# A change to a kernel

A Trainium2 kernel in raw Bass. Each change is traced through the code before it is run; then its result is given, and at the end why.

## The inputs

From the reference program:

~~~python
D_MODEL = 2048
BATCH = 1
SEQ = 256
DEPTH = 1
BW = D_MODEL // 4
N_BRANCH = 3
HG_HEADS = 4
HG_DIM = BW // HG_HEADS
HG_CHUNK = 16
S5_GROUP = 16
S5_GROUPS = BW // S5_GROUP
S5_STATE = 64
DT_MIN = 0.001
DT_MAX = 0.1
SB_HEADS = 4
SB_DIM = BW // SB_HEADS
SB_BLOCK = 128
D_FF = 256 * ((8 * D_MODEL // 3 + 255) // 256)
CONV_W = 3
EPS = 1e-6
IN_COLS = 8 * BW + N_BRANCH * D_MODEL
kernel_name = "hybrid_hgrn2_s5_stickbreak_block"
_drawn_inputs = setup_inputs
def setup_inputs(seed: int = 0) -> dict:
    key = jax.random.key(seed)
    ks = jax.random.split(key, 24)
    f32 = jnp.float32
    nrm = lambda k, shape, s: jax.random.normal(k, shape, f32) * s
    gain = lambda k, shape: 1.0 + 0.02 * jax.random.normal(k, shape, f32)
    return {
        "x": nrm(ks[0], (BATCH, SEQ, D_MODEL), 1.0),
        "w_in": nrm(ks[1], (DEPTH, D_MODEL, IN_COLS), D_MODEL ** -0.5),
        "norm_mix_g": gain(ks[2], (DEPTH, D_MODEL)),
        "hg_lb_logits": nrm(ks[3], (DEPTH, BW), 0.1),
        "hg_norm_g": gain(ks[4], (DEPTH, BW)),
        "s5_a_re": -0.5 + nrm(ks[5], (DEPTH, S5_GROUPS, S5_STATE), 0.01),
        "s5_a_im": math.pi * jnp.arange(S5_STATE, dtype=f32) + nrm(ks[6], (DEPTH, S5_GROUPS, S5_STATE), 0.01),
        "s5_b_re": nrm(ks[7], (DEPTH, S5_GROUPS, S5_STATE, S5_GROUP), (2 * S5_GROUP) ** -0.5),
        "s5_b_im": nrm(ks[8], (DEPTH, S5_GROUPS, S5_STATE, S5_GROUP), (2 * S5_GROUP) ** -0.5),
        "s5_c_re": nrm(ks[9], (DEPTH, S5_GROUPS, S5_GROUP, S5_STATE), (2 * S5_STATE) ** -0.5),
        "s5_c_im": nrm(ks[10], (DEPTH, S5_GROUPS, S5_GROUP, S5_STATE), (2 * S5_STATE) ** -0.5),
        "s5_d": nrm(ks[11], (DEPTH, BW), 1.0),
        "s5_log_dt": jax.random.uniform(ks[12], (DEPTH, S5_GROUPS), f32, math.log(DT_MIN), math.log(DT_MAX)),
        "s5_w_glu": nrm(ks[13], (DEPTH, BW, 2 * BW), BW ** -0.5),
        "sb_q_g": gain(ks[14], (DEPTH, SB_DIM)),
        "sb_k_g": gain(ks[15], (DEPTH, SB_DIM)),
        "w_branch": nrm(ks[16], (DEPTH, N_BRANCH, BW, D_MODEL), BW ** -0.5),
        "w_out": nrm(ks[17], (DEPTH, D_MODEL, D_MODEL), D_MODEL ** -0.5),
        "norm_ffn_g": gain(ks[18], (DEPTH, D_MODEL)),
        "w_up": nrm(ks[19], (DEPTH, D_MODEL, 2 * D_FF), D_MODEL ** -0.5),
        "conv_w": nrm(ks[20], (DEPTH, CONV_W, 2 * D_FF), CONV_W ** -0.5),
        "w_down": nrm(ks[21], (DEPTH, D_FF, D_MODEL), D_FF ** -0.5),
    }
def setup_inputs(seed=0):
    import zlib
    import numpy as np
    out = dict(_drawn_inputs(seed))
    spreads = {}
    factors = {'norm_mix_g': 3.145,
     'hg_norm_g': 8.0,
     's5_a_re': 64.0,
     's5_a_im': 45.656,
     's5_b_re': 64.0,
     's5_b_im': 63.28,
     's5_c_re': 63.4,
     's5_c_im': 64.0,
     's5_log_dt': 46.64,
     'sb_q_g': 24.622,
     'sb_k_g': 26.676,
     'norm_ffn_g': 11.202}
    for name, (base, spread) in spreads.items():
        noise = np.random.default_rng([zlib.crc32(name.encode()), seed]).standard_normal(out[name].shape)
        drawn = base * np.exp(spread * noise) if base else spread * noise
        out[name] = __import__('jax').numpy.asarray(drawn.astype(out[name].dtype))
    for name, factor in factors.items():
        out[name] = (out[name] * factor).astype(out[name].dtype)
    return out
~~~

## The kernel

This version passes the check below. Parts that the changes do not touch are left out, as marked.

~~~python
import math
from contextlib import ExitStack
import concourse.bass as bass
from concourse import mybir
F32 = mybir.dt.float32
F32R = mybir.dt.float32r
I32 = mybir.dt.int32
U8 = mybir.dt.uint8
ALU = mybir.AluOpType
ACT = mybir.ActivationFunctionType
P = 128
D_MODEL = 2048
SEQ = 256
BW = D_MODEL // 4
HEADS = BW // P
D_FF = 256 * ((8 * D_MODEL // 3 + 255) // 256)
KT = D_MODEL // P
FT = D_FF // P
CT = BW // P
N_BRANCH = 3
S5_GROUPS, S5_STATE, S5_CH = 32, 64, 16
ST = S5_GROUPS * S5_STATE // P
EPS = 1e-6
LEVELS = 8
HG_F, HG_Q, HG_I, HG_G, S5_U, SB_Q, SB_K, SB_V = range(8)
RING = 4
PIECE = 8
BANKS = 4
DOWN_PIECES = [PIECE] * (FT // PIECE) + [FT % PIECE]
IN_TILES = 8 * CT + N_BRANCH * KT
GLU_TILES = 2 * CT
BR_TILES = N_BRANCH * KT
OUT_TILES = KT
UP_TILES = 2 * FT
DOWN_TILES = KT
GLU_T = IN_TILES
BR_T = GLU_T + GLU_TILES
OUT_T = BR_T + BR_TILES
UP_T = OUT_T + OUT_TILES
DOWN_T = UP_T + UP_TILES
GLU_P = 2 * IN_TILES
BR_P = GLU_P + GLU_TILES // 2
OUT_P = BR_P + 2 * KT
UP_P = OUT_P + 2 * OUT_TILES
DOWN_P = UP_P + 2 * UP_TILES
assert all(x % RING == 0 for x in (GLU_P, BR_P, OUT_P, UP_P, DOWN_P, GLU_T, BR_T, OUT_T, UP_T, DOWN_T))
PRODUCTS = (["norm1", "s5_bT"] + ["lev0", "lev1", "hg_vT"] + [f"lev{k}" for k in range(2, LEVELS + 1)]
            + ["hg_o", "hg_ss", "q_ss", "k_ss", "sb_vT", "z0", "z1", "within0", "within1", "sb_o"]
            + ["bu0", "bu1", "bu2", "s5_y0", "bu3", "bu4", "s5_y1", "bu5", "bu6", "s5_y2", "bu7", "s5_y3", "norm2"])
M = {name: m for m, name in enumerate(PRODUCTS)}
AT = {"norm1": 6, "s5_bT": 8, "hg_vT": 14, "hg_o": 29, "hg_ss": 30, "q_ss": 34, "k_ss": 34, "sb_vT": 35,
# ... lines 52 to 55 left out
TABLE_AT = [42, 47, 54, 60]
HEAD_ORDER = [("x", 0), ("w", 0), ("x", 1), ("w", 1), ("x", 2), ("x", 3), ("w", 2), ("w", 3)]
MAGIC = 12582912.0
LN2 = math.log(2.0)
LN2_HI = 0.693359375
COARSE = 3072.0
TWO_PI = 6.283185307179586
TWO_PI_HI = 6.28125
BELOW_PI = 3.1415925
def layer(nc, xT, w_in, w_glu, w_br, w_out, w_up, w_down, norm_mix, norm_ffn, hg_gain, s5_small, s5_b, s5_c,
          s5_skip, sb_gain, conv, out):
    ctx = ExitStack()
    with ctx:
        def sb(name, shape, dt=F32, scope=None):
            return (scope or ctx).enter_context(nc.sbuf_tensor(name, shape, dt))
# ... lines 71 to 74 left out
        ones = sb("ones", [P, P])
        eye = sb("eye", [P, P])
        upper = sb("upper", [P, P])
        lower = sb("lower", [P, P])
# ... lines 79 to 83 left out
        skip_s5 = sb("skip_s5", [P, CT])
        half_pi = sb("half_pi", [P, 1])
        taps = sb("taps", [P, UP_TILES, 3])
        rstd = sb("rstd", [P, SEQ])
# ... lines 88 to 122 left out
        def group(g):
            return proj0[:, g, :, :] if g < 5 else proj1[:, g - 5, :, :]
        def proj(n):
            return group(n // CT)[:, n % CT, :] if n < 8 * CT else gates[:, n - 8 * CT, :]
        def flat(x):
            return x.rearrange("p a b -> p (a b)")
        T = [tmp[:, i, :] for i in range(7)]
        T4 = [t.rearrange("p (c t) -> p c t", c=4) for t in T]
        T2 = [tmp[:, i, :].rearrange("p (s t) -> p s t", t=P) for i in range(7)]
        bank = [ctx.enter_context(nc.psum_tensor(f"bank{b}", [P, 512], F32)) for b in range(BANKS)]
        pair = [ctx.enter_context(nc.psum_tensor(f"pair{b}", [P, 1024], F32)) for b in range(2)]
        def product(name):
            return pair[M[name] % 2]
        sems = {}
        def S(name):
            if name not in sems:
                sems[name] = ctx.enter_context(nc.semaphore(name))
            return sems[name]
        raw_landed = [S(f"raw_landed{s}") for s in range(RING)]
        hi_ready, lo_ready, piece_used = S("hi_ready"), S("lo_ready"), S("piece_used")
# ... lines 143 to 145 left out
        counts = {}
        def link(eng, ins, name):
            counts[name] = counts.get(name, 0) + 1
            ins.then_inc(S(name), 1)
            eng.wait_ge(S(name), counts[name])
        def wait_product(eng, name):
            eng.wait_ge(product_done, M[name] + 1)
        def taken(ins, name):
            return ins.then_inc(pair_taken[M[name] % 2], 1)
        def wait_taken(eng, name):
            eng.wait_ge(pair_taken[M[name] % 2], M[name] // 2 + 1)
        block = ctx.enter_context(nc.Block())
        @block.sync
        def _(sp):
            def load(p, c, src, width=PIECE * P):
                if not (isinstance(p, int) and p < RING):
                    sp.wait_ge(lo_ready, p - (RING - 1))
                sp.dma_start(raw[c % RING][:, 0:width], src).then_inc(raw_landed[c % RING], 16)
# ... lines 164 to 198 left out
        def _(pe):
            def piece(b, p, c, blocks, rhs, first, last):
                if p is not None:
                    pe.wait_ge(lo_ready, p + 1)
                w, l = w_hi[c % RING], w_lo[c % RING]
                for n, k in enumerate(blocks):
                    a = rhs(n)
                    pe.matmul(bank[b][:, :], w[:, k * P:(k + 1) * P], a.rearrange("p a t -> p (a t)"),
                              start=first and n == 0, stop=False, skip_group_check=True)
                    mm = pe.matmul(bank[b][:, 0:SEQ], l[:, k * P:(k + 1) * P], a[:, 0, :],
                                   start=False, stop=last and n == len(blocks) - 1, skip_group_check=True)
                return mm
            def bank_free(n):
                if not (isinstance(n, int) and n < BANKS):
                    pe.wait_ge(tile_summed, n - (BANKS - 1))
            def start_product(name):
                m = M[name]
                if m >= 2:
                    pe.wait_ge(pair_taken[m % 2], m // 2)
                return product(name)
            def fp32_product(name, ops):
                out_ = start_product(name)
                for (p0, p1, c0, c1), lhsT, rhs, start, stop in ops:
                    mm = pe.matmul(out_[p0:p1, c0:c1], lhsT, rhs, start=start, stop=stop, skip_group_check=True)
                mm.then_inc(product_done, 1)
            def transposes(name, blocks):
                out_ = start_product(name)
                for i, b in enumerate(blocks):
                    mm = pe.transpose(out_[:, i * P:(i + 1) * P], b, eye[:, :])
                mm.then_inc(product_done, 1)
            def level(k):
                if k == 0:
                    pe.wait_ge(S("hg_k"), 1)
                    pe.wait_ge(tile_scaled, CT * (HG_Q + 1))
                    ops = [((0, P, (4 * b + h) * P, (4 * b + h + 1) * P), T4[2][:, h, b * P:(b + 1) * P],
                            group(HG_Q)[:, h, b * P:(b + 1) * P], True, True) for b in range(2) for h in range(HEADS)]
                else:
                    pe.wait_ge(S("hg_factors"), 2 * k)
                    W = T4[4 + k % 2]
                    if k < LEVELS:
                        ops = [((0, P, (4 * b + h) * P, (4 * b + h + 1) * P), W[:, h, b * P:(b + 1) * P],
                                W[:, h, b * P:(b + 1) * P], True, True) for b in range(2) for h in range(HEADS)]
                    else:
                        ops = [((0, P, h * P, (h + 1) * P), W[:, h, 0:P], W[:, h, P:SEQ], True, True) for h in range(HEADS)]
                fp32_product(f"lev{k}", ops)
            def mixers(n):
                if n == AT["norm1"]:
                    pe.wait_ge(S("x_sq_sum"), 4)
                    fp32_product("norm1", [((0, P, 0, SEQ), ones[:, :], squares[:, 0, :], True, True)])
                if n == AT["s5_bT"]:
                    pe.wait_ge(S("s5_bb"), 4)
# ... lines 250 to 256 left out
                if n == AT["hg_o"]:
# ... lines 258 to 261 left out
                    for h in range(HEADS):
                        ops += [((0, P, h * SEQ, h * SEQ + P), v[:, h, :], T2[6][:, h, :], True, True),
                                ((0, P, h * SEQ + P, (h + 1) * SEQ), v[:, h, :], T2[0][:, h, :], True, False),
                                ((0, P, h * SEQ + P, (h + 1) * SEQ), v[:, 4 + h, :], T2[6][:, 4 + h, :], False, True)]
                    fp32_product("hg_o", ops)
                for name, sem, src in (("hg_ss", None, T[1]), ("q_ss", "q_sq", T[0]), ("k_ss", "k_sq", T[1])):
                    if n == AT[name]:
                        if sem:
                            pe.wait_ge(S(sem), 1)
                        else:
                            wait_taken(pe, "hg_o")
                        fp32_product(name, [((0, P, c * 512, (c + 1) * 512), ones[:, :], src[:, c * 512:(c + 1) * 512], True, True)
                                            for c in range(2)])
                if n == AT["sb_vT"]:
                    pe.wait_ge(tile_scaled, CT * (SB_V + 1))
                    transposes("sb_vT", [group(SB_V)[:, h, b * P:(b + 1) * P] for b in range(2) for h in range(HEADS)])
                for hh in range(2):
                    if n == AT[f"z{hh}"]:
                        pe.wait_ge(S("q_normed"), 1)
                        pe.wait_ge(S("k_normed"), 1)
                        q, k = group(SB_Q), group(SB_K)
                        fp32_product(f"z{hh}", [((0, P, i * SEQ, (i + 1) * SEQ), k[:, 2 * hh + i, 0:P], q[:, 2 * hh + i, :], True, True)
                                                for i in range(2)]
                                     + [((0, P, 512 + i * P, 512 + (i + 1) * P), k[:, 2 * hh + i, P:SEQ], q[:, 2 * hh + i, P:SEQ], True, True)
                                        for i in range(2)])
                    if n == AT[f"within{hh}"]:
# ... lines 288 to 290 left out
                        for i in range(2):
                            ops += [((0, P, i * SEQ, (i + 1) * SEQ), lower[:, :], sp_[:, i * SEQ:(i + 1) * SEQ], True, False),
                                    ((0, P, i * SEQ + P, (i + 1) * SEQ), ones[:, :], sp_[:, 512 + i * P:512 + (i + 1) * P], False, True)]
                        for i in range(2):
                            ops += [((0, P, 512 + i * P, 512 + (i + 1) * P), lower[:, :], sp_[:, 512 + i * P:512 + (i + 1) * P], True, True)]
                        fp32_product(f"within{hh}", ops)
                if n == AT["sb_o"]:
# ... lines 298 to 302 left out
                    for h in range(HEADS):
                        at = 768 * (h // 2)
                        i = h % 2
                        ops += [((0, P, h * SEQ, (h + 1) * SEQ), v[:, h, :], w[:, at + i * SEQ:at + (i + 1) * SEQ], True, False),
                                ((0, P, h * SEQ + P, (h + 1) * SEQ), v[:, 4 + h, :], w[:, at + 512 + i * P:at + 512 + (i + 1) * P], False, True)]
                    fp32_product("sb_o", ops)
                for k in range(8):
                    if n == AT[f"bu{k}"]:
# ... lines 311 to 314 left out
                        for i in range(2):
                            for r in range(2):
                                s = 2 * k + i
                                rows = slice(32 * (s % 4), 32 * (s % 4) + 32)
                                ops.append(((0, P, (2 * i + r) * SEQ, (2 * i + r + 1) * SEQ), s5_bT[rows, r, s // 4, :],
                                            group(S5_U)[rows, s // 4, :], True, True))
                        fp32_product(f"bu{k}", ops)
                for c in range(CT):
# ... lines 323 to 327 left out
            def a_in_block(n, k):
                if n == 0:
                    pe.wait_ge(S("a_in_lo"), k + 1)
                return a_in[:, k, :, :]
            for n in range(IN_TILES):
                bank_free(n)
# ... lines 334 to 338 left out
            for m in range(CT):
                for i in range(2):
                    n = GLU_T + 2 * m + i
                    bank_free(n)
                    mm = piece(n % BANKS, GLU_P + m if i == 0 else None, GLU_P + m, range(CT * i, CT * (i + 1)),
                               lambda k: glu_in[:, k, :, :], True, True)
                    mm.then_inc(piece_used if i else S("glu_first"), 1)
            pe.wait_ge(S("o_split"), 2)
            def branch_tile(i, j):
                t = 3 * j
                for b, (c, lo, src) in enumerate(((0, 0, o_hg), (0, CT, o_sb), (1, 0, o_s5))):
                    n = i * (3 * RING) + (BR_T + t + b)
                    bank_free(n)
                    if b == 2:
                        pe.wait_ge(S("o_s5_lo"), CT)
                    mm = piece((t + b) % BANKS, i * (2 * RING) + (BR_P + 2 * j + c) if b != 1 else None, 2 * j + c,
                               range(lo, lo + CT), lambda k: src[:, k, :, :], True, True)
                    mm.then_inc(S("br_first") if b == 0 else piece_used, 1)
            with pe.Fori(0, KT // RING) as i:
                for j in range(RING):
                    branch_tile(i, j)
            def after(sem, j, k, src):
                if j == 0:
                    pe.wait_ge(S(sem), k + 1)
                return src[:, k, :, :]
            with pe.Fori(0, OUT_TILES // BANKS) as i:
                for j in range(BANKS):
# ... lines 366 to 370 left out
            def up_body(i):
                for j in range(BANKS):
                    bank_free(i * BANKS + (UP_T + j))
                    for h in range(2):
                        mm = piece(j, i * (2 * BANKS) + (UP_P + 2 * j + h), 2 * j + h, range(PIECE),
                                   lambda k: after("h2_lo", j if isinstance(i, int) else 1, PIECE * h + k, h2), h == 0, h == 1)
                        mm.then_inc(piece_used, 1)
                    if isinstance(i, int) and j == 0:
                        pe.wait_ge(S("x1_sq_sum"), KT)
                        fp32_product("norm2", [((0, P, 0, SEQ), ones[:, :], root[:, :], True, True)])
            up_body(0)
            with pe.Fori(1, UP_TILES // BANKS) as i:
# ... lines 383 to 396 left out
        HG_FF, HG_QQ, HG_II, HG_GG, UU, SQ, SK = (group(g) for g in (HG_F, HG_Q, HG_I, HG_G, S5_U, SB_Q, SB_K))
        Z = tmp[:, 0:2, :].rearrange("p a b -> p (a b)")[:, 0:1536]
        LOG1P = tmp[:, 2:4, :].rearrange("p a b -> p (a b)")[:, 0:1536]
        SOFTP = tmp[:, 4:6, :].rearrange("p a b -> p (a b)")[:, 0:1536]
        def halves(x, h):
            v = x.rearrange("p c (n r t) -> p (c n) r t", r=2, t=h)
            return v[:, :, 0, :], v[:, :, 1, :]
        def bc(x, shape):
            return x.broadcast_to(shape)
        def s5_tables(g):
            return (T4[2], T4[3]) if g % 2 == 0 else (T4[0], T4[1])
        def s5_slice(k):
            return slice(2 * (k % 2), 2 * (k % 2) + 2)
        SIDX = {n: i for i, n in enumerate(("dt", "mag", "theta", "turns", "turns_lo", "r", "cos", "sin", "t1", "t2", "t3", "zr", "zi"))}
        def s5v(name):
            return s5_t[:, SIDX[name], :]
        @block.scalar
        def _(act_e):
            def hi(i, per, p0, blocks=PIECE):
                p, s = i * per + p0, p0 % RING
                act_e.wait_ge(raw_landed[s], i * (16 * per // RING) + 16 * (p0 // RING + 1))
                if not (isinstance(p, int) and p < RING):
                    act_e.wait_ge(piece_used, p - (RING - 1))
                act_e.activation(w_hi[s][:, 0:blocks * P], raw[s][:, 0:blocks * P], ACT.Copy).then_inc(hi_ready, 1)
            def copy_half(n, j, done, value):
                act_e.wait_ge(done, value)
                if not (isinstance(n, int) and n < 2):
                    act_e.wait_ge(tile_summed, n - 1)
                act_e.activation(half[j % 2][:, :], bank[j % BANKS][:, SEQ:2 * SEQ], ACT.Copy).then_inc(half_copied, 1)
            def run(name, out_, in_, func, **kw):
                link(act_e, act_e.activation(out_, in_, func, **kw), name)
            def rough_root(name, y, v):
                act_e.wait_ge(S(name + "_var"), 1)
                run(name + "_root", y, v, ACT.Ln)
                run(name + "_root", y, y, ACT.Exp, scale=-0.5)
            def sigmoid_gates(b):
                act_e.wait_ge(tile_scaled, 8 * CT + 4 * (b + 1))
                g = flat(gates[:, 4 * b:4 * b + 4, :])
                act_e.activation(g, g, ACT.Sigmoid).then_inc(S("gate_ready"), 1)
            def mixers(n):
                if n == 4:
                    act_e.wait_ge(S("s5_r"), 1)
                    run("s5_sin", s5v("sin"), s5v("r"), ACT.Sin)
                    run("s5_absr", s5v("t2"), s5v("r"), ACT.Abs)
                    run("s5_cos", s5v("cos"), s5v("t2"), ACT.Sin, scale=-1.0, bias=half_pi[:, 0:1])
                    c_im = s5_cT[:, 1, :, :, :].rearrange("p s a c -> p (s a c)")
                    run("s5_cT_signed", c_im, c_im, ACT.Copy, scale=-1.0)
# ... lines 444 to 458 left out
                for k in range(1, LEVELS + 1):
                    if n == AT[f"lev{k}"]:
# ... lines 461 to 467 left out
                        W = halves(T4[4 + k % 2], 2 ** (k - 1))
# ... lines 469 to 508 left out
                for g in range(4):
                    if n == TABLE_AT[g] + 3:
# ... lines 511 to 513 left out
                        run("s5_table", flat(cos), flat(cos), ACT.Abs)
                        run("s5_table", flat(cos), flat(cos), ACT.Sin, scale=-6.283185, bias=half_pi[:, 0:1])
                if n == 74:
                    act_e.wait_ge(S("s5_y"), CT)
# ... lines 518 to 550 left out
            def glu_gate(m):
                act_e.wait_ge(tile_summed, GLU_T + 2 * m + 2)
                act_e.activation(HG_QQ[:, m, :], HG_QQ[:, m, :], ACT.Sigmoid).then_inc(S("glu_sig"), 1)
            def glu_split(m):
                act_e.wait_ge(S("glu_out"), m + 1)
                act_e.activation(o_s5[:, m, 0, :], HG_FF[:, m, :], ACT.Copy).then_inc(S("o_s5_hi"), 1)
# ... lines 557 to 565 left out
            def merged_hi(u, j):
                act_e.wait_ge(S("merged"), u + 1)
                act_e.activation(a_in[:, u, 0, :], merged[:, j % 2, :], ACT.Copy).then_inc(S("merged_hi"), 1)
            def branches(i, last):
                for j in range(RING):
                    for b in range(3):
# ... lines 572 to 579 left out
                        copy_half(n, 3 * j + b, done, value)
                    if not (isinstance(i, int) and i == 0 and j == 0):
                        merged_hi(i * RING + (j - 1), j - 1)
            branches(0, False)
            with act_e.Fori(1, KT // RING - 1) as i:
                branches(i, False)
            branches(KT // RING - 1, True)
            merged_hi(KT - 1, KT - 1)
            def outs(i, last):
                for j in range(BANKS):
                    for c in range(2):
                        if last and j >= 2:
                            hi(0, RING, UP_P + 2 * (j - 2) + c)
                        else:
                            hi(i, 2 * BANKS, OUT_P + 2 * (j + 2) + c)
                    copy_half(i * BANKS + (OUT_T + j), j, piece_used, i * (2 * BANKS) + (OUT_P + 2 * j + 2))
                    act_e.wait_ge(S("x1_ready"), i * BANKS + (j + 1))
                    t = i * BANKS + j
                    act_e.activation(h2[:, t, 0, :], x1[:, t, :], ACT.Copy, scale=gain_ffn[:, bass.ds(t, 1)]).then_inc(S("h2_hi"), 1)
            with act_e.Fori(0, OUT_TILES // BANKS - 1) as i:
                outs(i, False)
            outs(OUT_TILES // BANKS - 1, True)
            def tap2(t, j):
                act_e.wait_ge(S("up_scaled"), t + 1)
                if not (isinstance(t, int) and t < 4):
                    act_e.wait_ge(S("act_lo"), (t - 2) // 2 if isinstance(t, int) else conv_base(t, j))
                act_e.activation(convd[:, j % 4, :], padded[:, j % 2, 2:], ACT.Copy, scale=taps[:, t, 2:3]).then_inc(S("tap2"), 1)
            def ups(i, last):
                for j in range(BANKS):
                    first = isinstance(i, int) and i == 0
                    t = i * BANKS + j
                    if j % 2 == 1 and not (first and j < 3):
                        q = i * 2 + (j - 3) // 2
                        act_e.wait_ge(S("conv_done"), t - 1)
# ... lines 614 to 621 left out
                    copy_half(i * BANKS + (UP_T + j), j, piece_used, i * (2 * BANKS) + (UP_P + 2 * j + 2))
                    if not (first and j == 0):
                        tap2_at(i, j - 1)
                    if j % 2 == 1 and not (first and j < 3):
                        hidden_hi(q, j)
            def tap2_at(i, j):
                t = i * BANKS + j
                act_e.wait_ge(S("up_scaled"), t + 1)
                if not (isinstance(i, int) and t < 4):
                    act_e.wait_ge(S("act_lo"), i * 2 + (j // 2 - 1))
                act_e.activation(convd[:, j % 4, :], padded[:, j % 2, 2:], ACT.Copy, scale=taps[:, t, 2:3]).then_inc(S("tap2"), 1)
            def hidden_hi(q, j):
                act_e.wait_ge(S("hidden"), q + 1)
                act_e.activation(act[:, q, 0, :], convd[:, (j - 2) % 4, :], ACT.Copy).then_inc(S("act_hi"), 1)
            ups(0, False)
            with act_e.Fori(1, UP_TILES // BANKS - 1) as i:
                ups(i, False)
            ups(UP_TILES // BANKS - 1, True)
            tap2_at(UP_TILES // BANKS, -1)
            act_e.wait_ge(S("conv_done"), UP_TILES)
            act_e.activation(silu[:, :], convd[:, 2, :], ACT.Silu).then_inc(S("silu_done"), 1)
            hidden_hi(FT - 1, 1)
            def downs(i, last):
                n_p = len(DOWN_PIECES)
                for j in range(BANKS):
                    for c in range(n_p):
                        p = j * n_p + RING + c
                        if not last or p < BANKS * n_p:
                            hi(i, BANKS * n_p, DOWN_P + p, DOWN_PIECES[p % n_p])
                    copy_half(i * BANKS + (DOWN_T + j), j, piece_used, i * (BANKS * n_p) + (DOWN_P + n_p * (j + 1)))
            with act_e.Fori(0, DOWN_TILES // BANKS - 1) as i:
                downs(i, False)
            downs(DOWN_TILES // BANKS - 1, True)
        @block.vector
        def _(ve):
            def lo(i, per, p0, blocks=PIECE):
                p, s = i * per + p0, p0 % RING
                ve.wait_ge(hi_ready, p + 1)
                w = slice(0, blocks * P)
                ve.tensor_tensor(w_lo[s][:, w], raw[s][:, w], w_hi[s][:, w].bitcast(F32), ALU.subtract).then_inc(lo_ready, 1)
            def add_halves(n, j, dest):
                ve.wait_ge(half_copied, n + 1)
                ve.tensor_tensor(dest, bank[j % BANKS][:, 0:SEQ], half[j % 2][:, :], ALU.add).then_inc(tile_summed, 1)
            def tt(name, out_, a, b, op):
                link(ve, ve.tensor_tensor(out_, a, b, op), name)
            def ts(name, out_, a, s1, s2, op0, op1=None):
                ins = ve.tensor_scalar(out_, a, s1, None, op0) if op1 is None else ve.tensor_scalar(out_, a, s1, s2, op0, op1)
                link(ve, ins, name)
            def stt(name, out_, a, s_, b, op0, op1):
                link(ve, ve.scalar_tensor_tensor(out_, a, s_, b, op0, op1), name)
            def inverse_root(name, v, y, t):
                ve.wait_ge(S(name + "_root"), 2)
                tt(name + "_newton", t, y, y, ALU.mult)
                stt(name + "_newton", t, t, -0.5, v, ALU.mult, ALU.mult)
                stt(name + "_rstd", y, t, 1.5, y, ALU.add, ALU.mult)
            def token_norm(name):
                ve.wait_ge(S(name + "_root"), 2)
                tt(name + "_newton", rstd[:, :], root[:, :], root[:, :], ALU.mult)
                stt(name + "_newton", rstd[:, :], rstd[:, :], -0.5, var[:, :], ALU.mult, ALU.mult)
                stt(name + "_rstd", rstd[:, :], rstd[:, :], 1.5, root[:, :], ALU.add, ALU.mult)
            def mean(name, out_, of):
                wait_product(ve, name)
                n_feat = D_MODEL if name.startswith("norm") else P
                taken(ve.tensor_scalar(out_, product(name)[:, 0:of], 1.0 / n_feat, EPS, ALU.mult, ALU.add), name)
                wait_taken(ve, name)
            def exact_exp(out_, x):
                c, n_, r, p = "s5_setup", s5v("t1"), s5v("t2"), s5v("t3")
                ts(c, n_, x, 1.0 / LN2, MAGIC, ALU.mult, ALU.add)
                ts(c, n_, n_, MAGIC, None, ALU.subtract)
                stt(c, r, n_, -LN2_HI, x, ALU.mult, ALU.add)
                stt(c, r, n_, -(LN2 - LN2_HI), r, ALU.mult, ALU.add)
                ts(c, p, r, 1.0 / math.factorial(8), None, ALU.mult)
                for d in range(7, 0, -1):
                    stt(c, p, p, 1.0 / math.factorial(d), r, ALU.add, ALU.mult)
                bits = s5v("r").bitcast(I32)
                ts(c, n_, n_, -126.0, 127.0, ALU.max, ALU.min)
                ts(c, bits, n_, 127.0, None, ALU.add)
                ts(c, bits, bits, 23, None, ALU.logical_shift_left)
                stt(c, out_, p, 1.0, s5v("r"), ALU.add, ALU.mult)
            def s5_decay(part):
                if part == 0:
                    ve.wait_ge(S("s5_landed"), 16 * 11)
                    exact_exp(s5v("dt"), s5_in[:, 2, :])
                    tt("s5_setup", s5v("zr"), s5_in[:, 0, :], s5v("dt"), ALU.mult)
                else:
                    exact_exp(s5v("mag"), s5v("zr"))
            def s5_angle():
                c, li = "s5_setup", s5_in[:, 1, :]
                tt(c, s5v("theta"), li, s5v("dt"), ALU.mult)
                ts(c, s5v("t3"), s5v("theta"), 1.0 / TWO_PI, MAGIC, ALU.mult, ALU.add)
                ts(c, s5v("t3"), s5v("t3"), MAGIC, None, ALU.subtract)
                stt(c, s5v("theta"), s5v("t3"), -TWO_PI_HI, s5v("theta"), ALU.mult, ALU.add)
                stt(c, s5v("theta"), s5v("t3"), -(TWO_PI - TWO_PI_HI), s5v("theta"), ALU.mult, ALU.add)
                ts(c, s5v("turns"), s5v("theta"), 1.0 / TWO_PI, None, ALU.mult)
                ts(c, s5v("turns_lo"), s5v("turns"), COARSE, COARSE, ALU.add, ALU.subtract)
                tt(c, s5v("t3"), s5v("turns"), s5v("turns_lo"), ALU.subtract)
                ts(c, s5v("turns"), s5v("turns_lo"), 0.0, None, ALU.add)
                ts(c, s5v("turns_lo"), s5v("t3"), 0.0, None, ALU.add)
                ts("s5_r", s5v("r"), s5v("theta"), BELOW_PI, -BELOW_PI, ALU.min, ALU.max)
            def s5_input_gain():
                c, lr, li = "s5_setup", s5_in[:, 0, :], s5_in[:, 1, :]
                ve.wait_ge(S("s5_cos"), 1)
                tt(c, s5v("cos"), s5v("cos"), s5v("mag"), ALU.mult)
                ts(c, s5v("cos"), s5v("cos"), 1.0, None, ALU.subtract)
                tt(c, s5v("sin"), s5v("sin"), s5v("mag"), ALU.mult)
                tt(c, s5v("t1"), lr, lr, ALU.mult)
                tt(c, s5v("t2"), li, li, ALU.mult)
                tt(c, s5v("t1"), s5v("t1"), s5v("t2"), ALU.add)
                link(ve, ve.reciprocal(s5v("t3"), s5v("t1")), c)
                tt(c, s5v("t1"), s5v("cos"), lr, ALU.mult)
                tt(c, s5v("t2"), s5v("sin"), li, ALU.mult)
                tt(c, s5v("t1"), s5v("t1"), s5v("t2"), ALU.add)
                tt(c, s5v("zr"), s5v("t1"), s5v("t3"), ALU.mult)
                tt(c, s5v("t1"), s5v("sin"), lr, ALU.mult)
                tt(c, s5v("t2"), s5v("cos"), li, ALU.mult)
                tt(c, s5v("t1"), s5v("t1"), s5v("t2"), ALU.subtract)
                tt(c, s5v("zi"), s5v("t1"), s5v("t3"), ALU.mult)
            def s5_input_weights(r):
                c = "s5_setup"
                b = T[0].rearrange("p (r s c) -> p r s c", r=4, c=S5_CH)
                full = [P, ST, S5_CH]
                zr, zi = (bc(s5v(x).unsqueeze(2), full) for x in ("zr", "zi"))
                out_ = T[1].rearrange("p (r s g c) -> p r s g c", r=2, s=ST, g=2)
                tt(c, b[:, 2], b[:, r], zr, ALU.mult)
                tt(c, b[:, 3], b[:, 1 - r], zi, ALU.mult)
                for g in range(2):
                    rows = slice(64 * g, 64 * g + 64)
                    tt("s5_bb", out_[rows, r, :, g, :], b[rows, 2], b[rows, 3], ALU.add if r else ALU.subtract)
            def masks():
                ve.wait_ge(S("iota"), 3)
                diff, xor = T[4][:, 0:P].bitcast(I32), T[4][:, P:2 * P].bitcast(I32)
                row = T[4][:, 2 * P:3 * P].bitcast(I32)
                link(ve, ve.memset(half_pi[:, :], TWO_PI / 4), "masks")
                link(ve, ve.tensor_tensor(xor, xor, row, ALU.bitwise_xor), "masks")
                ts("masks", eye[:, :], diff, 0.0, None, ALU.is_equal)
                ts("masks", upper[:, :], diff, 0.0, None, ALU.is_gt)
                ts("masks", lower[:, :], diff, 0.0, None, ALU.is_lt)
                for k in range(1, LEVELS):
                    stt("masks", level_mask[:, k, :], xor, float(2 ** (k - 1)), upper[:, :], ALU.is_ge, ALU.mult)
            def mixers(n):
                if n == 1:
                    masks()
                if n == 2 or n == 3:
                    s5_decay(n - 2)
                if n == 4:
                    s5_angle()
                if n == 5:
                    s5_input_gain()
                if n == 6 or n == 7:
                    s5_input_weights(n - 6)
                if n == AT["norm1"] + 1:
                    mean("norm1", var[:, :], SEQ)
                    ve.nop().then_inc(S("norm1_var"), 1)
                    token_norm("norm1")
                if n == 10:
                    ve.wait_ge(S("hg_ln"), 1)
                    wait_product(ve, "s5_bT")
                    f = flat(HG_FF)
                    stt("hg_sp", T[2], f, 0.0, T[0], ALU.max, ALU.add)
                    stt("hg_lf", T[1], f, 0.0, T[0], ALU.min, ALU.subtract)
                    link(ve, ve.memset(T[3], 0.0), "hg_ex0")
                for k in range(1, LEVELS + 1):
                    if n == AT[f"lev{k}"]:
                        W = halves(T4[4 + k % 2], 2 ** (k - 1))
                        ve.wait_ge(S("hg_decay"), 2 * k)
                        ve.tensor_tensor(W[1], W[1], halves(HG_QQ, 2 ** (k - 1))[1], ALU.mult).then_inc(S("hg_factors"), 1)
                        ve.tensor_tensor(W[0], W[0], halves(T4[2], 2 ** (k - 1))[0], ALU.mult).then_inc(S("hg_factors"), 1)
                full = [P, 8, P]
                for k in range(LEVELS + 1):
                    if n == AT[f"lev{k}"] + 1:
                        wait_product(ve, f"lev{k}")
                        ps = product(f"lev{k}").rearrange("p (s t) -> p s t", t=P)
                        if k == 0:
                            ins = ve.tensor_tensor(T2[6], ps, bc(eye[:, :].unsqueeze(1), full), ALU.mult)
                        elif k < LEVELS:
                            ins = ve.copy_predicated(T2[6], bc(level_mask[:, k:k + 1, :], full), ps)
                        else:
                            ins = ve.tensor_copy(T[0][:, 0:512], product("lev8")[:, 0:512])
                        taken(ins, f"lev{k}")
                        wait_taken(ve, f"lev{k}")
                if n == AT["hg_ss"] + 1:
                    mean("hg_ss", T[2], 1024)
                    ve.nop().then_inc(S("hg_var"), 1)
                if n == AT["hg_ss"] + 2:
                    inverse_root("hg", T[2], T[3], T[4])
                if n == AT["hg_ss"] + 3:
                    ve.wait_ge(S("hg_sig"), 1)
                    tt("hg_norm", flat(HG_GG), flat(HG_GG), T[5], ALU.mult)
                    tt("hg_norm", flat(HG_II), flat(HG_II), T[3], ALU.mult)
                    for c in range(HEADS):
                        stt("hg_out", HG_GG[:, c, :], HG_II[:, c, :], gain_hg[:, c:c + 1], HG_GG[:, c, :], ALU.mult, ALU.mult)
                if n == AT["q_ss"] + 1:
                    mean("q_ss", T[2], 1024)
                    ve.nop().then_inc(S("q_var"), 1)
                    mean("k_ss", T[5], 1024)
                    ve.nop().then_inc(S("k_var"), 1)
                if n == AT["q_ss"] + 2:
                    inverse_root("q", T[2], T[3], T[4])
                    ts("sb_gain", gain_sb[:, 0:1], gain_sb[:, 0:1], P ** -0.5, None, ALU.mult)
                    stt("q_normed", flat(SQ), flat(SQ), gain_sb[:, 0:1], T[3], ALU.mult, ALU.mult)
                if n == AT["q_ss"] + 3:
                    inverse_root("k", T[5], T[6], T[4])
                    stt("k_normed", flat(SK), flat(SK), gain_sb[:, 1:2], T[6], ALU.mult, ALU.mult)
                def causal(name, x):
                    for hh in range(2):
                        for at, step in ((0, SEQ), (512, P)):
                            v = x[:, 768 * hh + at:768 * hh + at + 2 * step].rearrange("p (i t) -> p i t", i=2)[:, :, 0:P]
                            tt(name, v, v, bc(upper[:, :].unsqueeze(1), [P, 2, P]), ALU.mult)
# ... lines 830 to 842 left out
                for g in range(4):
                    if n == TABLE_AT[g] + 2:
                        ve.wait_ge(S("s5_phase"), 3 * (g + 1))
                        cos, sin = s5_tables(g)
                        for i in range(4):
                            s_ = 4 * g + i
                            stt("s5_phase2", cos[:, i, :], time_f[:, :], s5v("turns_lo")[:, s_:s_ + 1], cos[:, i, :], ALU.mult, ALU.add)
                        ts("s5_phase2", flat(sin), flat(cos), MAGIC, MAGIC, ALU.add, ALU.subtract)
                        tt("s5_phase2", flat(cos), flat(cos), flat(sin), ALU.subtract)
                for k in range(8):
                    if n == AT[f"bu{k}"] + 1:
# ... lines 854 to 868 left out
                        for y in (y_re, y_im):
                            for i in range(2):
                                v = y[:, i, :]
                                link(ve, ve.tensor_tensor_scan(v, bc(s5v("mag")[:, 2 * k + i:2 * k + i + 1], [P, SEQ]), v,
                                                               0.0, ALU.mult, ALU.add), "s5_scan")
                for c in range(CT):
# ... lines 875 to 881 left out
                if n == 74:
                    ve.wait_ge(S("gelu_sq"), 1)
                    ts("gelu_arg", T[4], T[4], 0.044715, 1.0, ALU.mult, ALU.add)
                    tt("gelu_arg", T[4], T[4], flat(UU), ALU.mult)
                if n == 75:
# ... lines 887 to 908 left out
            def glu_split(m):
                ve.wait_ge(S("o_s5_hi"), m + 1)
                ve.tensor_tensor(o_s5[:, m, 1, :], HG_FF[:, m, :], o_s5[:, m, 0, :].bitcast(F32), ALU.subtract)\
                    .then_inc(S("o_s5_lo"), 1)
# ... lines 913 to 921 left out
            def merged_lo(u, j):
                ve.wait_ge(S("merged_hi"), u + 1)
                ve.tensor_tensor(a_in[:, u, 1, :], merged[:, j % 2, :], a_in[:, u, 0, :].bitcast(F32), ALU.subtract)\
                    .then_inc(S("merged_lo"), 1)
            def branches(i, last):
                first = isinstance(i, int) and i == 0
                for j in range(RING):
                    for b in range(3):
                        if b:
                            if last and j >= 2:
                                lo(0, RING, OUT_P + 2 * (j - 2) + b - 1)
                            else:
                                lo(i, 2 * RING, BR_P + 2 * (j + 2) + b - 1, PIECE if b == 1 else CT)
                        if not (first and j < 2):
                            ve.wait_ge(S("merged"), i * RING + (j - 1))
                        add_halves(i * (3 * RING) + (BR_T + 3 * j + b), 3 * j + b, gated[:, (3 * j + b) % 6, :])
                    if not (first and j == 0):
                        merged_lo(i * RING + (j - 1), j - 1)
            branches(0, False)
            with ve.Fori(1, KT // RING - 1) as i:
                branches(i, False)
            branches(KT // RING - 1, True)
            merged_lo(KT - 1, KT - 1)
            def outs(i, last):
# ... lines 946 to 959 left out
            with ve.Fori(0, OUT_TILES // BANKS - 1) as i:
                outs(i, False)
            outs(OUT_TILES // BANKS - 1, True)
            def conv(i, j):
                t = i * BANKS + j
                ve.wait_ge(S("tap2"), t + 1)
                c = convd[:, j % 4, :]
                ve.scalar_tensor_tensor(c, padded[:, j % 2, 1:SEQ + 1], taps[:, t, 1:2], c, ALU.mult, ALU.add).then_inc(S("tap1"), 1)
                ve.wait_ge(S("tap1"), t + 1)
                ve.scalar_tensor_tensor(c, padded[:, j % 2, 0:SEQ], taps[:, t, 0:1], c, ALU.mult, ALU.add).then_inc(S("conv_done"), 1)
            def hidden(q, j):
                ve.wait_ge(S("silu_done"), q + 1)
                c = convd[:, (j - 2) % 4, :]
                ve.tensor_tensor(c, silu[:, :], c, ALU.mult).then_inc(S("hidden"), 1)
            def hidden_lo(q, j):
                ve.wait_ge(S("act_hi"), q + 1)
                ve.tensor_tensor(act[:, q, 1, :], convd[:, (j - 2) % 4, :], act[:, q, 0, :].bitcast(F32), ALU.subtract)\
                    .then_inc(S("act_lo"), 1)
            def ups(i, last):
                first = isinstance(i, int) and i == 0
                for j in range(BANKS):
                    pair_due = j % 2 == 1 and not (first and j < 3)
                    q = i * 2 + (j - 3) // 2
                    for c in range(2):
# ... lines 984 to 989 left out
                    if first and j == 1:
                        mean("norm2", var[:, :], SEQ)
                        ve.nop().then_inc(S("norm2_var"), 1)
                        token_norm("norm2")
                    if not (first and j < 2):
                        ve.wait_ge(S("up_scaled"), i * BANKS + (j - 1))
                    add_halves(i * BANKS + (UP_T + j), j, sum_u[:, j % 2, :])
                    if pair_due:
                        hidden(q, j)
                    if not (first and j == 0):
                        conv(i, j - 1)
                    if pair_due:
                        hidden_lo(q, j)
            ups(0, False)
            with ve.Fori(1, UP_TILES // BANKS - 1) as i:
                ups(i, False)
            ups(UP_TILES // BANKS - 1, True)
            conv(UP_TILES // BANKS, -1)
            hidden(FT - 1, 1)
            hidden_lo(FT - 1, 1)
            def downs(i, last):
                n_p = len(DOWN_PIECES)
                for j in range(BANKS):
                    for c in range(n_p):
                        p = j * n_p + RING + c
                        if not last or p < BANKS * n_p:
                            lo(i, BANKS * n_p, DOWN_P + p, DOWN_PIECES[p % n_p])
                    t = i * BANKS + j
                    add_halves(i * BANKS + (DOWN_T + j), j, convd[:, j, :])
                    ve.wait_ge(tile_summed, i * BANKS + (DOWN_T + j + 1))
                    ve.tensor_tensor(x1[:, t, :], x1[:, t, :], convd[:, j, :], ALU.add).then_inc(S("y_ready"), 1)
            with ve.Fori(0, DOWN_TILES // BANKS - 1) as i:
                downs(i, False)
            downs(DOWN_TILES // BANKS - 1, True)
        @block.gpsimd
        def _(pool):
            def tt(name, out_, a, b, op):
                link(pool, pool.tensor_tensor(out_, a, b, op), name)
            b = T[0].rearrange("p (r x) -> p r x", r=4)
            pool.dma_start(s5_in[:, :, :], s5_small).then_inc(S("s5_landed"), 16)
            pool.dma_start(b[:, 0:2, :], s5_b).then_inc(S("s5_landed"), 16)
            link(pool, pool.memset(s5_cT[:, :, :, :, :], 0.0), "s5_zero")
            for r in range(2):
                for g in range(2):
# ... lines 1034 to 1036 left out
            pool.dma_start(taps[:, :, :], conv).then_inc(S("s5_landed"), 16)
            link(pool, pool.memset(ones[:, :], 1.0), "ones")
            link(pool, pool.memset(T[1], 0.0), "s5_zero")
            ints = T[4].bitcast(I32)
            for c, (step, mult) in enumerate(((1, -1), (1, 0), (0, 1))):
                link(pool, pool.iota(ints[:, c * P:(c + 1) * P], [[step, P]], base=0, channel_multiplier=mult), "iota")
            link(pool, pool.iota(T[5][:, 0:SEQ].bitcast(I32), [[1, SEQ]], base=0, channel_multiplier=0), "time_i")
            link(pool, pool.tensor_copy(time_f[:, :], T[5][:, 0:SEQ].bitcast(I32)), "time_f")
            pool.wait_ge(S("x_sq"), 4)
            for m in (8, 4, 2, 1):
                tt("x_sq_sum", squares[:, 0:m, :], squares[:, 0:m, :], squares[:, m:2 * m, :], ALU.add)
            def scale(n):
                if n == 0:
                    pool.wait_ge(S("norm1_rstd"), 1)
                pool.wait_ge(tile_summed, n + 1)
                pool.tensor_tensor(proj(n), proj(n), rstd[:, :], ALU.mult).then_inc(tile_scaled, 1)
            def mixers(n):
                for k in range(1, LEVELS):
                    if n == AT[f"lev{k}"]:
                        pool.wait_ge(S("hg_decay"), 2 * k)
                        h = 2 ** (k - 1)
                        pre, suf = halves(T4[1], h), halves(T4[3], h)
                        shape = [P, 1024 // (2 * h), h]
                        tt("hg_segments", suf[0], suf[0], bc(pre[1][:, :, h - 1:h], shape), ALU.add)
                        tt("hg_segments", pre[1], pre[1], bc(pre[0][:, :, h - 1:h], shape), ALU.add)
                for g in range(4):
                    if n == TABLE_AT[g]:
                        cos, sin = s5_tables(g)
                        if g == 0:
                            pool.wait_ge(S("sb_ls"), 1)
                        if g == 1:
                            wait_product(pool, "sb_o")
                        tt("s5_phase", cos, bc(time_f[:, :].unsqueeze(1), [P, 4, SEQ]),
                           bc(s5v("turns")[:, 4 * g:4 * g + 4].unsqueeze(2), [P, 4, SEQ]), ALU.mult)
                        link(pool, pool.tensor_scalar(flat(sin), flat(cos), MAGIC, MAGIC, ALU.add, ALU.subtract), "s5_phase")
                        tt("s5_phase", flat(cos), flat(cos), flat(sin), ALU.subtract)
                for k in range(8):
                    if n == AT[f"bu{k}"] + 2:
                        pool.wait_ge(S("s5_scan"), 4 * (k + 1))
                        c = k // 2
                        if k % 2 == 0 and c > 0:
                            wait_product(pool, f"s5_y{c - 1}")
                        cos, sin = (t[:, s5_slice(k), :].rearrange("p a b -> p (a b)") for t in s5_tables(c))
                        h = slice(512 * (k % 2), 512 * (k % 2) + 512)
                        y_re, y_im = T[4][:, h], T[5][:, h]
                        t0, t1 = (proj1[:, 2, 2 * i:2 * i + 2, :].rearrange("p a b -> p (a b)") for i in range(2))
                        x = [proj1[:, r, s5_slice(k), :].rearrange("p a b -> p (a b)") for r in range(2)]
                        tt("s5_unrot", t0, y_re, cos, ALU.mult)
                        tt("s5_unrot", t1, y_im, sin, ALU.mult)
                        tt("s5_x", x[0], t0, t1, ALU.subtract)
                        tt("s5_unrot", t0, y_re, sin, ALU.mult)
                        tt("s5_unrot", t1, y_im, cos, ALU.mult)
                        tt("s5_x", x[1], t0, t1, ALU.add)
# ... lines 1090 to 1096 left out
            def merge(i):
                for j in range(RING):
                    u = i * RING + j
                    for b in range(3):
                        g = gated[:, (3 * j + b) % 6, :]
                        pool.wait_ge(tile_summed, i * (3 * RING) + (BR_T + 3 * j + b + 1))
                        pool.tensor_tensor(g, g, gates[:, i * (3 * RING) + (3 * j + b), :], ALU.mult).then_inc(S("gated"), 1)
                    if not (isinstance(i, int) and i == 0 and j < 2):
                        pool.wait_ge(S("merged_lo"), i * RING + (j - 1))
                    m = merged[:, j % 2, :]
# ... lines 1107 to 1113 left out
            pool.wait_ge(S("x1_ready"), 1)
            link(pool, pool.tensor_tensor(root[:, :], x1[:, 0, :], x1[:, 0, :], ALU.mult), "x1_sq_sum")
            with pool.Fori(1, KT) as i:
                pool.wait_ge(S("x1_ready"), i + 1)
# ... lines 1118 to 1120 left out
                pool.wait_ge(S("x1_sq_sum"), i + 1)
            link(pool, pool.memset(padded[:, :, 0:2], 0.0), "pad_zero")
            pool.wait_ge(S("norm2_rstd"), 1)
            def up_scale(i):
                for j in range(2):
                    t = i * 2 + j
                    pool.wait_ge(tile_summed, i * 2 + (UP_T + j + 1))
                    if not isinstance(i, int):
                        pool.wait_ge(S("conv_done"), t - 1)
                    pool.tensor_tensor(padded[:, j, 2:], sum_u[:, j, :], rstd[:, :], ALU.mult).then_inc(S("up_scaled"), 1)
# ... lines 1131 to 1137 left out
def kernel(**inputs):
# ... lines 1139 to 1143 left out
    def tiles(w, cols):
        return w.reshape(-1, P, w.shape[1] // P, P).transpose(2, 1, 0, 3)[cols]
    def pieces(w, cols):
        t = tiles(w, cols)
        return np.ascontiguousarray(t.reshape(len(cols), P, 2, width).transpose(0, 2, 1, 3).reshape(-1, P, width))
    def columns(v):
        return np.ascontiguousarray(v.reshape(-1, P).T)
    order = [1, 0, 2, 3, 4, 5, 6, 7]
    in_cols = [CT * g + c for g in order for c in range(CT)]
# ... lines 1153 to 1156 left out
    def states(v):
        v = v.reshape((ST, P) + v.shape[2:])
        return v.transpose((1, 0) + tuple(range(2, v.ndim)))
    arrays = {
        "xT": a["x"][0].reshape(SEQ, KT, P).transpose(2, 1, 0),
# ... lines 1162 to 1170 left out
        "s5_small": np.stack([states(a["s5_a_re"][0]), states(a["s5_a_im"][0]),
                              states(np.broadcast_to(a["s5_log_dt"][0][:, None], (S5_GROUPS, S5_STATE)))], 1),
        "s5_b": np.stack([states(a[k][0]).reshape(P, ST * S5_CH) for k in ("s5_b_re", "s5_b_im")], 1),
        "s5_c": np.stack([states(a[k][0].transpose(0, 2, 1)) for k in ("s5_c_re", "s5_c_im")], 1),
# ... lines 1175 to 1177 left out
    }
    nc = bacc.Bacc("TRN2", target_bir_lowering=False, num_devices=1)
    args = []
    for name, v in arrays.items():
        arrays[name] = v = np.ascontiguousarray(v)
        args.append(nc.dram_tensor(name, v.shape, mybir.dt.from_np(v.dtype), kind="ExternalInput").ap())
    args.append(nc.dram_tensor("out", (KT // BANKS, P, BANKS, SEQ), F32, kind="ExternalOutput").ap())
    layer(nc, **dict(zip(list(arrays) + ["out"], args)))
    r = run_bass_kernel_spmd(nc, [arrays], core_ids=[0])
    got = r.results[0]["out"]
    return np.ascontiguousarray(got.transpose(3, 0, 2, 1).reshape(1, SEQ, D_MODEL))
~~~

## The check

Each version is built for the chip and then run in the instruction-level simulator with its race detector on. The run must end, and the outputs must be finite and agree with the reference within bounds. A version can fail by a data race, a semaphore race, a deadlock, NaN or inf, wrong values, a read of memory that it has not written, or a refusal by the build. The simulator fills memory that was never written with NaN and refuses most reads of bytes that still belong to an earlier tile.

## Change 1, to the kernel above

~~~diff
--- before.py
+++ after.py
@@ -744,23 +744,28 @@
                 out_ = T[1].rearrange("p (r s g c) -> p r s g c", r=2, s=ST, g=2)
                 tt(c, b[:, 2], b[:, r], zr, ALU.mult)
                 tt(c, b[:, 3], b[:, 1 - r], zi, ALU.mult)
+                ve.wait_ge(S("s5_zero"), 2)
                 for g in range(2):
                     rows = slice(64 * g, 64 * g + 64)
                     tt("s5_bb", out_[rows, r, :, g, :], b[rows, 2], b[rows, 3], ALU.add if r else ALU.subtract)
-            def masks():
+            def masks(of_levels):
                 ve.wait_ge(S("iota"), 3)
                 diff, xor = T[4][:, 0:P].bitcast(I32), T[4][:, P:2 * P].bitcast(I32)
                 row = T[4][:, 2 * P:3 * P].bitcast(I32)
-                link(ve, ve.memset(half_pi[:, :], TWO_PI / 4), "masks")
+                if not of_levels:
+                    ts("masks", eye[:, :], diff, 0.0, None, ALU.is_equal)
+                    return
                 link(ve, ve.tensor_tensor(xor, xor, row, ALU.bitwise_xor), "masks")
-                ts("masks", eye[:, :], diff, 0.0, None, ALU.is_equal)
                 ts("masks", upper[:, :], diff, 0.0, None, ALU.is_gt)
                 ts("masks", lower[:, :], diff, 0.0, None, ALU.is_lt)
                 for k in range(1, LEVELS):
                     stt("masks", level_mask[:, k, :], xor, float(2 ** (k - 1)), upper[:, :], ALU.is_ge, ALU.mult)
             def mixers(n):
                 if n == 1:
-                    masks()
+                    link(ve, ve.memset(half_pi[:, :], TWO_PI / 4), "half_pi")
+                    masks(False)
+                if n == 9:
+                    masks(True)
                 if n == 2 or n == 3:
                     s5_decay(n - 2)
                 if n == 4:
~~~

### Trace

1. The diff, in order.
- `s5_input_weights`: adds `ve.wait_ge(S("s5_zero"), 2)` before the writes of `T[1]`.
- `masks` gains an argument. `masks(False)` writes only `eye` from `diff` in `T[4]`. `masks(True)` writes `xor`, `upper`, `lower` and `level_mask`.
- The memset of `half_pi` moves out of `masks` and increments a new semaphore, `half_pi`.
- Vector `mixers(1)` does `half_pi` and `eye`. Vector `mixers(9)` does the rest.

2. The new wait. Can `s5_zero` reach 2, and can different increments meet that value? The printed Pool code links `s5_zero` twice: the memset of `s5_cT` gives 1 and the memset of `T[1]` gives 2. `link` makes Pool wait for 1 before it goes on, so the value 2 means the second memset is complete. Neither memset waits on Vector. The printed wait between them is only `link`'s own; lines 1034 to 1036 in that loop are left out. The old path to that memset, `iota` at 3, already lay behind the same lines. The new wait therefore adds no dependency that the old code lacked: `masks(False)` still waits `iota` 3 at n=1, and Pool issues the iotas only after waiting `s5_zero` 2. The wait is redundant and satisfiable.

3. Semaphore counts of `masks`. Before, the links gave memset 1, xor 2, eye 3, upper 4, lower 5, and k=1..7 gave 6..12. After, eye is 1, xor 2, upper 3, lower 4, and the level masks 5..11. `counts[name]` is a build-time count, taken in the order in which Vector code is traced, so each link waits for its own value. `half_pi` is a separate name with count 1. No printed line outside the helper waits on `masks`. Partly left-out PE and Scalar parts could, but nothing printed shows it.

4. `half_pi` readers. Scalar at n=4 reads it as a bias after `act_e.wait_ge(S("s5_r"), 1)`. Vector increments `s5_r` in `s5_angle()` at n=4, long after n=1, where `link` had waited for the memset. The table-time readers come later on Scalar still. Each read follows a completed write.

5. `eye` readers. PE first uses it in the `s5_bT` transposes at n=8, after `pe.wait_ge(S("s5_bb"), 4)`. Vector raises `s5_bb` twice in each of n=6 and n=7: values 1, 2, 3, 4. These come after the linked `eye` write at n=1. Vector itself reads `eye` at `lev0` + 1. The int32 source `diff` and fp32 output of `is_equal` are unchanged. Moving it before the xor is harmless, since `diff` is columns 0 to 127 and `xor` is columns 128 to 255.

6. Do the integers in `T[4]` survive from n=1 to n=9? This is the serious question, because the last read of that scratch now comes eight tiles later. Printed Vector work in between:
- n=2 and 3, `exact_exp` uses `t1`, `t2`, `t3`, `r` in `s5_t`.
- n=4 and 5 use `s5_t` and `s5_in`.
- n=6 and 7 use `T[0]` (through `b`) and `T[1]`.
- n=7, `mean("norm1")` and `token_norm` use `var`, `root` and `rstd`.

None writes `T[4]`. Pool, after the iotas, writes `T[5]`, `time_f`, `squares` and scaled `proj` tiles. Its first mixer work is at `lev1`, on `T[1]` and `T[3]`. Scalar's printed n=4 work uses `s5_t` and `s5_cT`. Scalar lines 444 to 458 are left out, so their use of scratch cannot be read; the printed consumer at n=10 takes its result from `T[0]`. No printed line overwrites `T[4]` in the window.

7. Could `squares` share bytes with `T[4]`? Its declaration is left out. The Scalar squares awaited by `x_sq` 4 are summed by Pool after the iotas. If they overlapped `T[4]`, the n=1 reads of the old version would already stand unordered against Pool's sums of them. The printed names are distinct, and nothing shows an alias.

8. The first later writer of `T[4]`. `W = T4[4 + k % 2]`: k=1 uses `T4[5]`, k=2 uses `T4[4]`, k=3 uses `T4[5]`. Vector's read at n=9 must precede Scalar's fill for k=2. Scalar's level factors come from the log decays in `T[1]` and the segment sums, whose first producer is `hg_lf` in Vector's n=10 block. Pool at `lev1` waits `hg_decay` 2, then updates segments. The exact Scalar wait is in lines 461 to 467, left out, but the data needed derive from the n=10 results. Vector reaches n=10 only after `link` waited for `masks` 11. The late reads are thus completed before any such producer.

9. Same-engine hazards. The Trainium skill's VectorE page warns that DRAIN does not make a same-engine read after write safe. Every operation in both halves goes through `link`, which waits on its own increment. The xor is waited for before the seven level masks, and `upper` at 3 before its use as an operand. `xor` is in-place with identical addresses. In the printed `mixers` blocks the neighbour after it is n=10's `hg_ln` wait; `link` has waited for each operation at n=9, so nothing overlaps.

10. First reads of the moved outputs.
- `level_mask[1]` is read by `copy_predicated` at `AT["lev1"] + 1`. Vector at `AT["lev1"]` waits `hg_decay` 2, which depends on n=10 results, so a live schedule has that index at 10 or later, past n=9.
- `level_mask[7]` is read later on Vector, after `masks` 11.
- `upper` is next read in `causal`, for the z products, after `q_ss` at 34.
- `lower` is read by PE in `within0`, which takes the softplus data made from `z0`. `z0` waits `q_normed`, a Vector increment at n=36, far after n=9.

Each first read has a completed writer.

11. Does n=9 occur and can it block? The caller of Vector `mixers` is left out, but blocks for n=7 and n=10 are both required by the passing flow and n=9 lies between. Its only external wait is `iota` 3, met since n=1. The eleven short operations delay Vector but wait on no other engine, so no cycle forms. The repeated wait is on a counter whose printed increments end at 3.

12. Weighing. No printed line gives a fault. The riskiest access is the delayed read of the iota integers in `T[4]` at n=9; it is closed against the printed writers by the n=10 `hg_lf` producer following `link(..., "masks")`. Residual doubt lies in left-out Scalar lines that might use `T[4]` early or wait on the old count of `masks`. The forecast is a pass.

Verdict before the run: it passes the check (chance of passing: 90 in 100).

### Result

The version passed the check.

## Why change 1 passed

A near version read memory that it had not written, or went out of bounds:

~~~text
RuntimeError: Attempt to read data for sbuf tensor eye (id: 21) accessed memory that's uninitialized
~~~

From that version to this one:

~~~diff
--- before.py
+++ after.py
@@ -749,10 +749,12 @@
                     rows = slice(64 * g, 64 * g + 64)
                     tt("s5_bb", out_[rows, r, :, g, :], b[rows, 2], b[rows, 3], ALU.add if r else ALU.subtract)
-            def masks():
+            def masks(of_levels):
                 ve.wait_ge(S("iota"), 3)
                 diff, xor = T[4][:, 0:P].bitcast(I32), T[4][:, P:2 * P].bitcast(I32)
                 row = T[4][:, 2 * P:3 * P].bitcast(I32)
+                if not of_levels:
+                    ts("masks", eye[:, :], diff, 0.0, None, ALU.is_equal)
+                    return
                 link(ve, ve.tensor_tensor(xor, xor, row, ALU.bitwise_xor), "masks")
-                ts("masks", eye[:, :], diff, 0.0, None, ALU.is_equal)
                 ts("masks", upper[:, :], diff, 0.0, None, ALU.is_gt)
                 ts("masks", lower[:, :], diff, 0.0, None, ALU.is_lt)
@@ -762,6 +764,7 @@
                 if n == 1:
                     link(ve, ve.memset(half_pi[:, :], TWO_PI / 4), "half_pi")
+                    masks(False)
                 if n == 9:
-                    masks()
+                    masks(True)
                 if n == 2 or n == 3:
                     s5_decay(n - 2)
~~~

The order most easily broken is that of `eye` and its first reader. The helper `transposes` reads `eye[:, :]`, and PE's `s5_bT` block at n=8 (its body is left out) is guarded by `pe.wait_ge(S("s5_bb"), 4)`. That wait counts Vector's input-weight writes at n=6 and n=7 (two each). It carries `eye` only if Vector wrote it earlier.

Here `masks(False)` at n=1 runs `ts("masks", eye[:, :], diff, ...)`, and `link` makes Vector wait for it before going on. By the time `s5_bb` is 4, `eye` is complete.

In the near version the whole of `masks()` ran at n=9. At n=8 `s5_bb` could already be 4 while nothing had written `eye`. The message names `eye` as read uninitialised; that the reader was this transpose is likely, since the message names no instruction. The lines that differ give `masks` its argument, move the `eye` write into the early branch and add the `masks(False)` call at n=1; apart from `eye`, the work at n=9 is the same.

The other outputs can wait for n=9: the printed reads of `level_mask` and `upper` on Vector come later, and `lower` is read by PE at `within0`, behind `q_normed` from n=36. Apart from the in-place xor of `masks(True)` itself, the iota integers in `T[4]` stay unwritten by the printed code until the level factors. The rule, that a wait covers only writes issued and completed before its increment, comes from the code, and the message shows the failure to keep it.

On a chip. No chip run of this version is shown, and a pass in the simulator leaves that open.

The trace in hindsight. Step 5 decided it: `eye` at n=1, four `s5_bb` increments at n=6 and n=7, first use at n=8.

Step 11 is false in "eleven short operations": `masks(True)` issues ten (xor, `upper`, `lower`, seven level masks). Eleven is the total count of `masks`, `eye` included.

Step 9's "the neighbour after it is n=10's `hg_ln` wait" rests on the left-out Vector loop. Steps 6 to 8 rest partly on left-out Scalar lines and declarations, as does step 3 on waits for `masks`. The pass settles for the simulator that none of these broke the run. Step 12 ranked the late `T[4]` read as riskiest, whereas the near version failed on `eye`, which step 5 had closed.

To carry over. When a group of constant set-up writes is moved later or split, find the first reader of each constant on every engine, and check that the semaphore it waits on is incremented after that constant's write has completed.
